# A change to a kernel

A Trainium2 kernel in Tile for eight cores. Each change is traced through the code before it is run; then its result is given, and at the end why.

## The inputs

From the reference program:

~~~python
D_MODEL = 2048
BATCH = 1
SEQ = 256
DEPTH = 1
SSM_WIDTH = D_MODEL // 2
SSM_GROUP = 16
SSM_GROUPS = SSM_WIDTH // SSM_GROUP
SSM_STATE = 64
DT_MIN = 0.001
DT_MAX = 0.1
ATTN_HEADS = 8
HEAD_DIM = 128
ATTN_WIDTH = ATTN_HEADS * HEAD_DIM
MOBA_BLOCK = 256
MOBA_TOPK = 3
Q_BLOCK = 128
REL_BUCKETS = 32
REL_MAX_DIST = 128
D_FF = 4 * D_MODEL
N_MOD = 6
EPS = 1e-6
NEG_INF = -1e30
IN_WIDTH = SSM_WIDTH + 3 * ATTN_WIDTH + 2 * D_MODEL
kernel_name = "hybrid_s5_moba_gated_block"
~~~

The reference program's inputs, by name, type and shape, before any split over the cores:

~~~text
x: bfloat16 [1, 256, 2048]
c: bfloat16 [1, 2048]
rel_bias: bfloat16 [32, 8]
w_ada: bfloat16 [1, 2048, 12288]
b_ada: bfloat16 [1, 12288]
norm_mix_g: bfloat16 [1, 2048]
w_in: bfloat16 [1, 2048, 8192]
ssm_a_re: bfloat16 [1, 64, 64]
ssm_a_im: bfloat16 [1, 64, 64]
ssm_log_dt: bfloat16 [1, 64]
ssm_b_re: bfloat16 [1, 64, 64, 16]
ssm_b_im: bfloat16 [1, 64, 64, 16]
ssm_c_re: bfloat16 [1, 64, 16, 64]
ssm_c_im: bfloat16 [1, 64, 16, 64]
ssm_d: bfloat16 [1, 1024]
w_glu: bfloat16 [1, 1024, 1024]
b_glu: bfloat16 [1, 1024]
w_proj_ssm: bfloat16 [1, 1024, 2048]
w_proj_attn: bfloat16 [1, 1024, 2048]
w_out: bfloat16 [1, 2048, 2048]
norm_mlp_g: bfloat16 [1, 2048]
w_ff1: bfloat16 [1, 2048, 8192]
w_ff2: bfloat16 [1, 8192, 2048]
norm_final_g: bfloat16 [2048]
~~~

## The kernel

This version passes the check below.

~~~python
import math
import numpy as np
import concourse.bass as bass
import concourse.tile as tile
from concourse import mybir
BF = mybir.dt.bfloat16
F32 = mybir.dt.float32
AF = mybir.ActivationFunctionType
OP = mybir.AluOpType
AX = mybir.AxisListType
GROUPS = [list(range(8))]
ALL = ("core_a", "core_b", "hbm")
EPS = 1e-6
MAGIC = 12582912.0
NB = 383
def input_shard_spec():
    return {
        "norm_mix_g": (None, ALL),
        "norm_mlp_g": (None, ALL),
        "ssm_a_re": (None, ALL, None),
        "ssm_a_im": (None, ALL, None),
        "ssm_log_dt": (None, ALL),
        "ssm_b_re": (None, ALL, None, None),
        "ssm_b_im": (None, ALL, None, None),
        "ssm_c_re": (None, ALL, None, None),
        "ssm_c_im": (None, ALL, None, None),
        "ssm_d": (None, ALL),
        "w_glu": (None, None, ALL),
        "b_glu": (None, ALL),
        "w_proj_ssm": (None, None, ALL),
        "w_proj_attn": (None, None, ALL),
        "w_out": (None, None, ALL),
        "w_ff1": (None, None, ALL),
        "w_ff2": (None, ALL, None),
    }
def _consts():
    import ml_dtypes
    parts = {}
    cols = []
    pos = 0
    def put(name, arr):
        nonlocal pos
        full = np.zeros((128, arr.shape[1]), np.float32)
        full[: arr.shape[0]] = arr
        parts[name] = (pos, arr.shape[1])
        cols.append(full)
        pos += arr.shape[1]
    p = np.arange(128)
    put("maskc", (p[:, None] // 16 == np.arange(8)[None, :]).astype(np.float32))
    ms = np.zeros((128, 4, 8), np.float32)
    for s in range(4):
        for i in range(128):
            ms[i, s, 2 * s + i // 64] = 1.0
    put("masks", ms.reshape(128, 32))
    put("ownt", (p[:, None] == 4 * np.arange(32)[None, :]).astype(np.float32))
    put("sameq", (p[:, None] // 4 == p[None, :] // 4).astype(np.float32))
    put("time", np.broadcast_to(np.arange(256, dtype=np.float32)[None, :], (128, 256)))
    put("anti", np.eye(128)[::-1])
    put("mtok", (p[:, None] % 32 == p[None, :] % 32).astype(np.float32))
    rel = np.arange(256)
    nf = np.maximum(rel, 1).astype(np.float32)
    large = 16 + (np.log(nf / np.float32(16)) / np.float32(math.log(8)) * np.float32(16)).astype(np.int32)
    bucket = np.where(rel < 16, rel, np.minimum(large, 31))
    e = np.zeros((33, NB), np.float32)
    for n in range(NB):
        if n <= 255:
            e[bucket[255 - n], n] = 1.0
        else:
            e[32, n] = -1e30
    put("onehot", e)
    return np.concatenate(cols, axis=1).astype(ml_dtypes.bfloat16), parts
def kernel(tc: tile.TileContext, ins: dict, outs: list) -> None:
    from contextlib import ExitStack
    import ml_dtypes
    nc = tc.nc
    V, S, G, PE = nc.vector, nc.scalar, nc.gpsimd, nc.tensor
    carr, cpos = _consts()
    csplit = cpos["anti"][0]
    cdram = nc.inline_tensor(carr, name="kconsts")
    idram = nc.inline_tensor(np.eye(128).astype(ml_dtypes.bfloat16), name="kident")
    wdram = nc.dram_tensor("bias_rows", [1, 384], BF)
    with ExitStack() as st:
        P = st.enter_context(tc.sbuf_pool(name="keep", bufs=1))
        PS = st.enter_context(tc.psum_pool(name="ps", bufs=1))
        def T(shape, dt=BF, name=None, **kw):
            return P.tile(shape, dt, name=name, **kw)
        def mmt(shape, dt=F32, name="mm"):
            return PS.tile(shape, dt, name=name, tag="mm", bufs=5)
        def tpt(shape, dt=BF, name="tp"):
            return PS.tile(shape, dt, name=name, tag="tp", bufs=2)
        misc = PS.tile([128, 512], F32, name="misc")
        modps = misc[:, 0:24].rearrange("p (m e) -> p m e", e=2)
        aall = T([128, 8, 2], F32, "aall")
        ball = T([128, 8, 3], F32, "ball")
        yall = T([128, 8, 256], BF, "yall")
        attall = T([128, 8, 256], BF, "attall")
        ysall = T([128, 8, 256], BF, "ysall")
        mall = T([128, 2, 8, 256], BF, "mall")
        x1all = T([128, 2, 8, 262], BF, "x1all")
        xrall = T([128, 8, 64], BF, "xrall")
        g2all = T([128, 8, 2], F32, "g2all")
        finall = mall[:].rearrange("p h r f -> p (h r f)").rearrange("p (r f) -> p r f", r=8)
        dsts = {
            "a": aall[:],
            "b": ball[:],
            "y": yall[:],
            "att": attall[:],
            "ys": ysall[:],
            "m0": mall[:, 0],
            "m1": mall[:, 1],
            "x0": x1all[:, 0],
            "x1": x1all[:, 1],
            "xr": xrall[:],
            "g2": g2all[:],
            "r0": yall[:],
            "r1": attall[:],
            "fin": finall,
        }
        names = list(dsts)
        cc = st.enter_context(
            tc.collective(replica_groups=GROUPS, shared_outs=[dsts[n] for n in names[:11]], sems=len(names))
        )
        st.enter_context(tc.manual_schedule())
        def xchg(n, src, pat, key):
            dst, sem = dsts[n], cc.sems[names.index(n)]
            inc = cc.remote_dma_broadcast_einops(dst, src, remote_sem=sem, **{key: pat})
            cc.wait_inc(sem, inc, acquire=[dst])
        def gather(n, src):
            xchg(n, src, "R p f -> S p R f", "repeat")
        def scatter(n, src):
            xchg(n, src, "R p S f -> S p R f", "rearrange")
        issued = []
        DEPTH = 4
        def load(out, in_, free=False):
            d = nc.sync.dma_start(out=out, in_=in_)
            if not free and len(issued) >= DEPTH:
                tc.add_manual_dep(
                    d.ins,
                    issued[-DEPTH].ins.name,
                    mybir.DependencyInfo(mybir.DependencyClass.Sync, mybir.DependencyReason.DATA),
                    reason="stream order",
                )
            issued.append(d)
            return d
        def load_k(t, src, nk, step=4, **kw):
            for k in range(0, nk, step):
                load(t[:, k : k + step], src[:, k : k + step], **kw)
        win_src = ins["w_in"][0].rearrange("(k p) n -> p k n", p=128)
        f1src = ins["w_ff1"][0].rearrange("(k p) n -> p k n", p=128)
        f2src = ins["w_ff2"][0].rearrange("(k p) (j h c) -> p k j h c", p=128, j=4, h=2)
        ada, wp, wg, wpj, wf1, wf2 = {}, {}, {}, {}, {}, {}
        def load_ada(m, **kw):
            ada[m] = P.tile([128, 16, 256], BF, name=f"ada{m}", tag="R8", bufs=4)
            load_k(ada[m], wada_src[:, :, bass.ds(pid * 256 + m * 2048, 256)], 16, **kw)
        def load_wp(s, **kw):
            wp[s] = P.tile([128, 16, 128], BF, name=f"wp{s}", tag="W4", bufs=4)
            load_k(wp[s], win_src[:, :, bass.ds(pid * 128 + s * 1024, 128)], 16, **kw)
        def load_wg(s):
            wg[s] = T([128, 16, 256], BF, f"wg{s}", tag=("A8", "E8")[s])
            load_k(wg[s], win_src[:, :, bass.ds(pid * 256 + 4096 + s * 2048, 256)], 16)
        def load_pj(name, src):
            wpj[name] = P.tile([128, 8, 256], BF, name=name, tag="W4", bufs=4)
            load_k(wpj[name], src.rearrange("(k p) n -> p k n", p=128), 8)
        def load_wf1(h):
            if h < 2:
                t = T([128, 16, 256], BF, f"wf1_{h}", tag=("X8", "A8")[h])
                wf1[h] = t[:]
            else:
                if h == 2:
                    load.pair = T([128, 2, 16, 256], BF, "wf1_23", tag="C16")
                wf1[h] = load.pair[:, h - 2]
            load_k(wf1[h], f1src[:, :, h * 256 : (h + 1) * 256], 16)
        def load_wf2(h, j):
            if j % 2 == 0:
                t = P.tile([128, 2, 8, 256], BF, name=f"wf2_{h}_{j}", tag="R8", bufs=4)
                wf2[h, j], wf2[h, j + 1] = t[:, 0], t[:, 1]
            load_k(wf2[h, j], f2src[:, :, j, h], 8)
        sp = nc.sync
        rowsc = T([16, 128], BF, "rowsc")
        sp.dma_start(out=rowsc[:], in_=ins["c"][0].rearrange("(k p) -> k p", p=128))
        identt = T([128, 128], BF, "identt")
        S.dma_start(out=identt[:], in_=idram[:, :])
        ident = identt[:]
        xin = T([128, 2, 2048], BF, "xin", tag="A8")
        def load_x(q, b):
            load(
                xin[:, b, q * 1024 : (q + 1) * 1024],
                ins["x"][0, b * 128 : (b + 1) * 128, q * 1024 : (q + 1) * 1024],
                free=True,
            )
        load_x(0, 0)
        load_x(0, 1)
        rowsB = T([8, 128], BF, "rowsB")
        rowsD = T([4, 128], BF, "rowsD")
        ldt = T([4, 2], BF, "ldt")
        cnat = T([128, 2, 64], BF, "cnat")
        bnat = T([128, 2, 4, 16], BF, "bnat")
        rowsA = T([14, 128], BF, "rowsA")
        G.dma_start(out=ldt[:], in_=ins["ssm_log_dt"][0].rearrange("(s l) -> s l", l=2))
        G.dma_start(out=rowsB[0:4, :], in_=ins["ssm_a_re"][0].rearrange("(s l) n -> s (l n)", l=2))
        G.dma_start(out=rowsB[4:8, :], in_=ins["ssm_a_im"][0].rearrange("(s l) n -> s (l n)", l=2))
        cb = T([128, carr.shape[1]], BF, "cb")
        G.dma_start(out=cb[:, 0:csplit], in_=cdram[:, 0:csplit])
        S.dma_start(out=rowsA[12:14, :], in_=ins["norm_mix_g"][0].rearrange("(j p) -> j p", p=128))
        half = T([128, 2], F32, "half")
        V.memset(half[:], -0.5)
        actw = T([128, 1], F32, "actw")
        S.activation(actw[:], half[:, 0:1], AF.Exp)
        pid = nc.partition_id()
        wada_src = ins["w_ada"][0].rearrange("(k p) n -> p k n", p=128)
        xtk = T([128, 512], BF, "xtk")
        sp.dma_start(out=xtk[:], in_=ins["x"][0, bass.ds(pid * 32, 32), :].rearrange("t (q c) -> (t q) c", q=4))
        load_ada(1, free=True)
        bada = ins["b_ada"][0].rearrange("(m f) -> m f", f=2048)
        for j in range(2):
            S.dma_start(out=rowsA[6 * j : 6 * j + 6, :], in_=bada[:, bass.ds(pid * 256 + j * 128, 128)])
        load_x(1, 0)
        load_x(1, 1)
        load_ada(0, free=True)
        for i, n in enumerate(("ssm_b_re", "ssm_b_im")):
            G.dma_start(out=bnat[:, i], in_=ins[n][0].rearrange("(s l) n p -> (l n) s p", l=2))
        for i, n in enumerate(("ssm_c_re", "ssm_c_im")):
            G.dma_start(out=cnat[:, i], in_=ins[n][0].rearrange("g p n -> (g p) n"))
        load_wp(0)
        tbl = T([33, 1], BF, "tbl")
        V.memset(tbl[:], 1.0)
        sp.dma_start(out=tbl[0:32, :], in_=ins["rel_bias"][:, bass.ds(pid, 1)])
        sp.dma_start(out=rowsD[0:2, :], in_=ins["norm_mlp_g"][0].rearrange("(j p) -> j p", p=128))
        load_wp(1)
        sp.dma_start(out=rowsD[2:3, :], in_=ins["b_glu"][:, :])
        sp.dma_start(out=rowsD[3:4, :], in_=ins["ssm_d"][:, :])
        load_wp(2)
        load_wp(3)
        load(cb[:, csplit:], cdram[:, csplit:])
        load_wg(0)
        load_wg(1)
        wglu = T([128, 8, 128], BF, "wglu")
        load(wglu[:], ins["w_glu"][0].rearrange("(k p) n -> p k n", p=128))
        def C(name, nr=128):
            o, w = cpos[name]
            return cb[0:nr, o : o + w]
        onesf = T([128, 128], F32, "onesf")
        V.memset(onesf[:], 1.0)
        onesb = T([128, 1], BF, "onesb")
        V.memset(onesb[:], 1.0)
        hpi = T([128, 1], F32, "hpi")
        V.memset(hpi[:], math.pi / 2)
        wbs = T([1, 384], BF, "wbs")
        V.memset(wbs[:], 0.0)
        hh = T([128, 16, 516], BF, "hh", tag="C16")
        hT, hL = hh[:, :, 0:258], hh[:, :, 258:516]
        V.memset(hL[:, :, 256:258], 0.0)
        warmt = T([128, 256], BF, "warmt")
        V.memset(warmt[:], 0.0)
        identf = T([128, 128], F32, "identf")
        V.tensor_copy(identf[:], ident)
        def warm(n):
            w = mmt([128, 256], F32, "warm")
            for _ in range(n):
                PE.matmul(w[:], warmt[:, 0:128], warmt[:], start=True, stop=True)
        pt = tpt([128, 16], BF, "cT")
        PE.transpose(pt[:], rowsc[:], ident[0:16, 0:16])
        colsC = T([128, 16], F32, "colsC")
        V.tensor_copy(colsC[:], pt[:])
        th = T([128, 16], F32, "csig")
        S.activation(th[:], colsC[:], AF.Tanh, scale=0.5)
        V.tensor_scalar(th[:], th[:], 0.5, 0.5, OP.mult, OP.add)
        cact = T([128, 16, 2], BF, "cact")
        V.tensor_tensor(th[:], th[:], colsC[:], OP.mult)
        V.tensor_copy(cact[:, :, 0], th[:])
        V.tensor_tensor(cact[:, :, 1], th[:], cact[:, :, 0], OP.subtract)
        dtr = T([4, 2, 64], F32, "dtr")
        S.activation(dtr[:], ldt[:].unsqueeze(2).broadcast_to([4, 2, 64]), AF.Exp)
        ptb = tpt([128, 8], BF, "rowsBT")
        PE.transpose(ptb[:], rowsB[:], ident[0:8, 0:8])
        dps = misc[:, 32:36]
        PE.transpose(dps, dtr[:].rearrange("s l n -> s (l n)"), identf[0:4, 0:4])
        colsB = T([128, 8], F32, "colsB")
        V.tensor_copy(colsB[:], ptb[:])
        areT, aimT = colsB[:, 0:4], colsB[:, 4:8]
        dtT = T([128, 4], F32, "dtT")
        V.tensor_copy(dtT[:], dps)
        mag = T([128, 4], F32, "mag")
        fr = T([128, 4], F32, "fr")
        tmp4 = T([128, 4], F32, "tmp4")
        V.tensor_tensor(mag[:], dtT[:], areT, OP.mult)
        V.tensor_tensor(fr[:], dtT[:], aimT, OP.mult)
        V.tensor_scalar(fr[:], fr[:], 1.0 / (2 * math.pi), None, OP.mult)
        V.tensor_scalar(tmp4[:], fr[:], MAGIC, MAGIC, OP.add, OP.subtract)
        V.tensor_tensor(fr[:], fr[:], tmp4[:], OP.subtract)
        S.activation(mag[:], mag[:], AF.Exp)
        abs4 = T([128, 4], F32, "abs4")
        V.scalar_tensor_tensor(abs4[:], fr[:], -1.0, fr[:], OP.mult, OP.max)
        xT = T([128, 16, 256], BF, "xT", tag="X8")
        def x_transpose(b, q, eng):
            tp = tpt([128, 8, 128], BF, "xTp")
            for i in range(8):
                k = q * 8 + i
                PE.transpose(tp[:, i], xin[:, b, k * 128 : (k + 1) * 128], ident)
            dst = xT[:, q * 8 : q * 8 + 8, b * 128 : (b + 1) * 128]
            if eng is S:
                S.copy(dst, tp[:])
            else:
                V.tensor_copy(dst, tp[:])
        def hi_part(k, eng):
            ak = aall[:, k // 2, k % 2 : k % 2 + 1]
            if eng is S:
                S.mul(hT[:, k, 0:256], xT[:, k], ak)
            else:
                V.tensor_scalar(hT[:, k, 0:256], xT[:, k], ak, None, OP.mult)
        def lo_part(k):
            f = P.tile([128, 256], F32, name="hf", bufs=3)
            S.mul(f[:], xT[:, k], aall[:, k // 2, k % 2 : k % 2 + 1])
            G.tensor_tensor(hL[:, k, 0:256], f[:], hT[:, k, 0:256], OP.subtract)
        modc = T([128, 6, 2], F32, "modc")
        def mod(m):
            for j in range(2):
                for k in range(16):
                    PE.matmul(
                        modps[:, 2 * m + j],
                        ada[m][:, k, j * 128 : (j + 1) * 128],
                        cact[:, k],
                        start=(k == 0),
                        stop=(k == 15),
                    )
        def mod_out(m):
            V.tensor_tensor(modc[:, m], modps[:, 2 * m : 2 * m + 2, 0], badaT[:, m], OP.add)
            V.tensor_tensor(modc[:, m], modps[:, 2 * m : 2 * m + 2, 1], modc[:, m], OP.add)
        x_transpose(0, 0, V)
        ab = T([128, 2, 4], F32, "ab")
        S.activation(ab[:, 1], fr[:], AF.Sin, scale=6.283185)
        S.activation(ab[:, 0], abs4[:], AF.Sin, scale=-6.283185, bias=hpi[:])
        x_transpose(1, 0, S)
        ph = T([128, 4, 256], F32, "ph", tag="G4")
        for s in range(4):
            S.mul(ph[:, s], C("time"), fr[:, s : s + 1])
        sameq = T([128, 128], F32, "sameq")
        V.tensor_copy(sameq[:], C("sameq"))
        pta = tpt([128, 14], BF, "rowsAT")
        PE.transpose(pta[:], rowsA[:], ident[0:14, 0:14])
        colsA = T([128, 14], F32, "colsA")
        V.tensor_copy(colsA[:], pta[:])
        badaT = colsA[:, 0:12].rearrange("p (j m) -> p m j", j=2)
        gmixT = T([128, 2], F32, "gmixT")
        V.tensor_scalar(gmixT[:], colsA[:, 12:14], math.sqrt(2048), None, OP.mult)
        abar = T([128, 2, 4], F32, "abar")
        V.tensor_tensor(abar[:], ab[:], mag[:].unsqueeze(1).broadcast_to([128, 2, 4]), OP.mult)
        den = T([128, 4], F32, "den")
        tmp5 = T([128, 4], F32, "tmp5")
        pre = T([128, 4], F32, "pre")
        fre = T([128, 4], F32, "fre")
        fim = T([128, 4], F32, "fim")
        V.tensor_tensor(den[:], areT, areT, OP.mult)
        V.tensor_tensor(tmp4[:], aimT, aimT, OP.mult)
        V.tensor_scalar(pre[:], abar[:, 0], 1.0, None, OP.subtract)
        V.tensor_tensor(fim[:], abar[:, 1], areT, OP.mult)
        V.tensor_tensor(den[:], den[:], tmp4[:], OP.add)
        V.tensor_tensor(fre[:], pre[:], areT, OP.mult)
        V.tensor_tensor(tmp5[:], pre[:], aimT, OP.mult)
        V.reciprocal(den[:], den[:])
        V.tensor_tensor(tmp4[:], abar[:, 1], aimT, OP.mult)
        V.tensor_tensor(fim[:], fim[:], tmp5[:], OP.subtract)
        V.tensor_tensor(fre[:], fre[:], tmp4[:], OP.add)
        V.tensor_tensor(fim[:], fim[:], den[:], OP.mult)
        V.tensor_tensor(fre[:], fre[:], den[:], OP.mult)
        bb = T([128, 2, 4, 16], F32, "bb")
        bt = T([128, 2, 4, 16], F32, "bt")
        fre_b = fre[:].unsqueeze(2).broadcast_to([128, 4, 16])
        fim_b = fim[:].unsqueeze(2).broadcast_to([128, 4, 16])
        V.tensor_tensor(bb[:, 0], bnat[:, 0], fre_b, OP.mult)
        V.tensor_tensor(bt[:, 0], bnat[:, 1], fim_b, OP.mult)
        V.tensor_tensor(bb[:, 1], bnat[:, 1], fre_b, OP.mult)
        V.tensor_tensor(bt[:, 1], bnat[:, 0], fim_b, OP.mult)
        V.tensor_tensor(bb[:, 0], bb[:, 0], bt[:, 0], OP.subtract)
        V.tensor_tensor(bb[:, 1], bb[:, 1], bt[:, 1], OP.add)
        asend = T([128, 2], F32, "asend")
        mod(1)
        mod_out(1)
        V.scalar_tensor_tensor(asend[:, 0:2], modc[:, 1], 1.0, gmixT[:], OP.add, OP.mult)
        gather("a", asend[:])
        msk = C("masks").rearrange("p (s g) -> p s g", s=4)
        bpad = T([128, 2, 4, 8, 16], BF, "bpad", tag="L2")
        for i in range(2):
            (V, G)[i].tensor_tensor(
                bpad[:, i],
                bb[:, i].unsqueeze(2).broadcast_to([128, 4, 8, 16]),
                msk.unsqueeze(3).broadcast_to([128, 4, 8, 16]),
                OP.mult,
            )
        x_transpose(0, 1, V)
        junk = T([128, 512], BF, "junk")
        sst = T([128, 1], F32, "sst")
        S.activation(junk[:], xtk[:], AF.Square, accum_out=sst[:])
        x_transpose(1, 1, S)
        bsend = T([128, 3], F32, "bsend")
        PE.matmul(misc[:, 36:37], sameq[:], sst[:], start=True, stop=True)
        V.tensor_scalar(sst[:], misc[:, 36:37], 2048 * EPS, None, OP.add)
        G.tensor_tensor(bsend[:, 2:3], sst[:], half[:, 0:1], OP.pow)
        BT = T([128, 2, 4, 128], BF, "BT")
        tb_ = tpt([128, 8, 128], BF, "tB")
        for i in range(2):
            for s in range(4):
                PE.transpose(tb_[:, i * 4 + s], bpad[:, i, s].rearrange("p g c -> p (g c)"), ident)
        S.copy(BT[:].rearrange("p i s c -> p (i s) c"), tb_[:])
        rd = T([128, 4, 256], F32, "rd", tag="H4")
        V.tensor_scalar(rd[:], ph[:], MAGIC, MAGIC, OP.add, OP.subtract)
        V.tensor_tensor(rd[:], ph[:], rd[:], OP.subtract)
        sins = T([128, 4, 2, 256], BF, "sins")
        cosT = T([128, 4, 256], BF, "cosT")
        S.activation(sins[:, :, 0], rd[:], AF.Sin, scale=6.283185)
        S.activation(sins[:, :, 1], rd[:], AF.Sin, scale=-6.283185)
        cpad = T([128, 2, 8, 64], BF, "cpad", tag="K2")
        for i in range(2):
            G.tensor_tensor(
                cpad[:, i],
                cnat[:, i].unsqueeze(1).broadcast_to([128, 8, 64]),
                C("maskc").unsqueeze(2).broadcast_to([128, 8, 64]),
                OP.mult,
            )
        for k in range(8):
            hi_part(k, V)
        warm(9)
        mod(0)
        mod_out(0)
        V.tensor_copy(bsend[:, 0:2], modc[:, 0])
        gather("b", bsend[:])
        for k in range(8, 16):
            hi_part(k, V)
        tc_ = tpt([128, 8, 128], BF, "tC")
        for i in range(2):
            for s in range(4):
                PE.transpose(
                    tc_[:, i * 4 + s], cpad[:, i].rearrange("p g n -> p (g n)")[:, s * 128 : (s + 1) * 128], ident
                )
        CR = T([128, 4, 128], BF, "CR")
        CIn = T([128, 4, 128], BF, "CIn")
        S.copy(CR[:], tc_[:, 0:4])
        S.mul(CIn[:], tc_[:, 4:8], -1.0)
        cp = T([128, 4, 256], F32, "cp", tag="I4")
        V.scalar_tensor_tensor(cp[:], rd[:], -1.0, rd[:], OP.mult, OP.max)
        S.activation(cosT[:], cp[:], AF.Sin, scale=-6.283185, bias=hpi[:])
        def proj(w, nm, cols=slice(0, 128)):
            ps = mmt([128, 258], F32, nm)
            for k in range(16):
                PE.matmul(ps[:], w[:, k, cols], hT[:, k], start=(k == 0), stop=(k == 15))
            return ps
        def bias_col(ps, nm, mul):
            t = P.tile([128, 1], F32, name=nm, tag="bcol", bufs=8)
            V.tensor_scalar(t[:], ps[:, 256:257], ps[:, 257:258], mul, OP.add, OP.mult)
            return t
        uf = T([128, 256], F32, "uf", tag="f1", bufs=2)
        uT = T([128, 256], BF, "uT")
        ups = mmt([128, 256], F32, "u")
        for k in range(16):
            PE.matmul(ups[:], wp[0][:, k], hT[:, k, 0:256], start=(k == 0), stop=(k == 15))
        msel = T([128, 8, 32], F32, "msel")
        V.tensor_tensor(
            msel[:],
            ball[:, :, 2:3].broadcast_to([128, 8, 32]),
            C("ownt").unsqueeze(1).broadcast_to([128, 8, 32]),
            OP.mult,
        )
        rb1 = T([128, 256], F32, "rb1")
        rb1q = T([128, 256], F32, "rb1q")
        PE.matmul(misc[:, 128:384], onesf[:], msel[:].rearrange("p r t -> p (r t)"), start=True, stop=True)
        S.copy(rb1[:], misc[:, 128:384])
        G.tensor_scalar(rb1q[:], rb1[:], 128 ** -0.5, None, OP.mult)
        ballf = ball[:, :, 0:2]
        hTr = hT.rearrange("p (r j) c -> p r j c", j=2)
        V.tensor_copy(hTr[:, :, :, 256], ballf)
        V.tensor_tensor(hTr[:, :, :, 257], ballf, hTr[:, :, :, 256], OP.subtract)
        ubp = misc[:, 40:42]
        for k in range(16):
            PE.matmul(ubp, wp[0][:, k], hT[:, k, 256:258], start=(k == 0), stop=(k == 15))
        V.tensor_tensor(uf[:], ups[:], rb1[:], OP.mult)
        ub = P.tile([128, 1], F32, name="ub", tag="bcol", bufs=8)
        V.tensor_scalar(ub[:], ubp[:, 0:1], ubp[:, 1:2], None, OP.add)
        V.tensor_scalar(uT[:], uf[:], ub[:], None, OP.add)
        zz = T([128, 4, 2, 256], BF, "zz", tag="G4")
        bus, t1s = {}, {}
        def ssm_in(s):
            bu = mmt([128, 2, 256], F32, "bu")
            for i in range(2):
                PE.matmul(bu[:, i], BT[:, i, s], uT[:], start=True, stop=True)
            b = P.tile([128, 2, 256], BF, name="bus", bufs=4)
            S.copy(b[:], bu[:])
            bus[s] = b
        fronts, rots = {}, {}
        def rot_front(s):
            b = bus[s]
            t1 = P.tile([128, 2, 256], BF, name="t1", bufs=2)
            t2 = P.tile([128, 2, 256], BF, name="t2", bufs=2)
            V.tensor_tensor(t1[:], b[:], cosT[:, s].unsqueeze(1).broadcast_to([128, 2, 256]), OP.mult)
            V.tensor_tensor(t2[:, 0], b[:, 1], sins[:, s, 0], OP.mult)
            V.tensor_tensor(t2[:, 1], b[:, 0], sins[:, s, 1], OP.mult)
            fronts[s] = t1, t2
        def rot_add(s):
            t1, t2 = fronts[s]
            V.tensor_tensor(t1[:], t1[:], t2[:], OP.add)
        def rot_scan(s):
            for i in range(2):
                V.tensor_tensor_scan(
                    zz[:, s, i],
                    mag[:, s : s + 1].broadcast_to([128, 256]),
                    fronts[s][0][:, i],
                    0.0,
                    OP.mult,
                    OP.add,
                )
        def rot_back(s):
            p1 = P.tile([128, 2, 256], BF, name="p1", bufs=2)
            p2 = P.tile([128, 2, 256], BF, name="p2", bufs=2)
            V.tensor_tensor(p1[:], zz[:, s], cosT[:, s].unsqueeze(1).broadcast_to([128, 2, 256]), OP.mult)
            V.tensor_tensor(p2[:], zz[:, s], sins[:, s], OP.mult)
            rots[s] = p1, p2
        yps = None
        def ssm_out(s, pp):
            p1, p2 = pp
            for n, (l, r) in enumerate(((CR, p1[:, 0]), (CIn, p1[:, 1]), (CR, p2[:, 1]), (CIn, p2[:, 0]))):
                PE.matmul(yps[:], l[:, s], r, start=(s == 0 and n == 0), stop=(s == 3 and n == 3))
        for k in range(6):
            lo_part(k)
        for s in range(4):
            ssm_in(s)
        ptd = tpt([128, 4], BF, "rowsDT")
        PE.transpose(ptd[:], rowsD[:], ident[0:4, 0:4])
        colsD = T([128, 4], F32, "colsD")
        S.copy(colsD[:], ptd[:])
        gmlpT, bgluT, dskT = colsD[:, 0:2], colsD[:, 2:3], colsD[:, 3:4]
        bgh = T([128, 1], F32, "bgh")
        S.mul(bgh[:], bgluT, 0.5)
        for k in range(6, 16):
            lo_part(k)
        qps = mmt([128, 258], F32, "q")
        for k in range(16):
            PE.matmul(qps[:], wp[1][:, k], hT[:, k], start=(k == 0), stop=False)
        rot_front(0)
        rot_add(0)
        rot_front(1)
        rot_scan(0)
        rot_add(1)
        rot_back(0)
        kps = mmt([128, 258], F32, "k")
        for k in range(16):
            PE.matmul(kps[:], wp[2][:, k], hT[:, k], start=(k == 0), stop=False)
        yps = mmt([128, 256], F32, "yps")
        ssm_out(0, rots[0])
        rot_front(2)
        rot_scan(1)
        rot_add(2)
        rot_back(1)
        vps = proj(wp[3], "v")
        ssm_out(1, rots[1])
        vT = T([128, 256], BF, "vT")
        V.tensor_tensor(vT[:], vps[:, 0:256], rb1[:], OP.mult)
        vb2 = bias_col(vps, "vb2", 2.0)
        rot_front(3)
        rot_scan(2)
        rot_add(3)
        rot_back(2)
        for ps, w in ((qps, wp[1]), (kps, wp[2])):
            for k in range(16):
                PE.matmul(ps[:], w[:, k], hL[:, k], start=False, stop=(k == 15))
        vtp = tpt([128, 2, 128], BF, "vtp")
        for b in range(2):
            PE.transpose(vtp[:, b], vT[:, b * 128 : (b + 1) * 128], ident)
        vv = T([128, 2, 128], BF, "vv")
        S.copy(vv[:], vtp[:])
        ssm_out(2, rots[2])
        rot_scan(3)
        rot_back(3)
        ssm_out(3, rots[3])
        PE.matmul(misc[0:1, 128 : 128 + NB], tbl[:, :], C("onehot", 33), start=True, stop=True)
        V.tensor_copy(wbs[:, 0:NB], misc[0:1, 128 : 128 + NB])
        G.dma_start(out=wdram[:, :], in_=wbs[:])
        yf = T([128, 256], F32, "yf", tag="f1", bufs=2)
        V.scalar_tensor_tensor(yf[:], uT[:], dskT, yps[:], OP.mult, OP.add)
        yg = T([128, 256], BF, "yg")
        S.activation(yg[:], yf[:], AF.Gelu_apprx_tanh)
        gather("y", yg[:])
        gb = T([128, 256], BF, "gb")
        G.dma_start(out=gb[:], in_=bass.AP(wdram, 0, [[1, 128], [1, 256]]))
        load_pj("wpa", ins["w_proj_attn"][0])
        load_ada(2)
        load_ada(4)
        load_pj("wps", ins["w_proj_ssm"][0])
        xown = T([128, 2, 256], BF, "xown")
        load(xown[:], ins["x"][0].rearrange("(b p) d -> p b d", p=128)[:, :, bass.ds(pid * 256, 256)])
        load_pj("wout0", ins["w_out"][0, 0:1024, :])
        load_pj("wout1", ins["w_out"][0, 1024:2048, :])
        load_ada(3)
        for h in range(4):
            load_wf1(h)
        load_ada(5)
        for h in range(2):
            for j in range(4):
                load_wf2(h, j)
        gfin = T([128, 512], BF, "gfin")
        for j in range(4):
            load(
                gfin[j * 32 : (j + 1) * 32, :],
                ins["norm_final_g"][j * 512 : (j + 1) * 512].unsqueeze(0).broadcast_to([32, 512]),
            )
        def split_hi_lo(ps, rb, mul, nm):
            f = T([128, 256], F32, nm + "f", tag="f1", bufs=2)
            hi = T([128, 256], BF, nm + "h")
            lo = T([128, 256], BF, nm + "l")
            bc = bias_col(ps, nm + "b", mul)
            V.tensor_tensor(f[:], ps[:, 0:256], rb[:], OP.mult)
            S.activation(hi[:], f[:], AF.Identity, bias=bc[:])
            V.scalar_tensor_tensor(lo[:], f[:], bc[:], hi[:], OP.add, OP.subtract)
            return hi, lo
        sig = T([128, 2, 2, 256], F32, "sig", tag="H4")
        def gate(s, j):
            ps = proj(wg[s], "gate", slice(j * 128, (j + 1) * 128))
            gz = P.tile([128, 256], F32, name="gz", bufs=2)
            gc = bias_col(ps, "gc", 0.5)
            V.tensor_tensor(gz[:], ps[:, 0:256], rb1[:], OP.mult)
            S.activation(sig[:, s, j], gz[:], AF.Tanh, bias=gc[:], scale=0.5)
        qH, qL = split_hi_lo(qps, rb1q, 128 ** -0.5, "q")
        kH, kL = split_hi_lo(kps, rb1, 1.0, "k")
        gate(0, 0)
        pT = T([128, 3, 128], BF, "pT")
        ptp = tpt([128, 3, 128], BF, "ptp")
        sps, pes = [], []
        for qb in range(2):
            nk = 128 * (qb + 1)
            sp = mmt([128, 256], F32, "score")
            qs = slice(qb * 128, (qb + 1) * 128)
            PE.matmul(sp[:, 0:nk], C("anti"), gb[:, 256 - nk : 256], start=True, stop=False)
            PE.matmul(sp[:, 0:nk], qH[:, qs], kH[:, 0:nk], start=False, stop=False)
            PE.matmul(sp[:, 0:nk], qH[:, qs], kL[:, 0:nk], start=False, stop=False)
            PE.matmul(sp[:, 0:nk], qL[:, qs], kH[:, 0:nk], start=False, stop=True)
            sps.append(sp)
        for qb in range(2):
            nk = 128 * (qb + 1)
            sp = sps[qb]
            nm = P.tile([128, 1], F32, name="nm", bufs=2)
            V.reduce_max(nm[:], sp[:, 0:nk], axis=AX.X)
            V.tensor_scalar(nm[:], nm[:], -1.0, None, OP.mult)
            pe = P.tile([128, 256], BF, name="pe", bufs=2)
            rsum = P.tile([128, 1], F32, name="rsum", bufs=2)
            S.activation(pe[:, 0:nk], sp[:, 0:nk], AF.Exp, bias=nm[:], accum_out=rsum[:])
            pes.append((pe, rsum))
        gate(0, 1)
        for qb in range(2):
            nk = 128 * (qb + 1)
            pe, rsum = pes[qb]
            V.reciprocal(rsum[:], rsum[:])
            V.tensor_scalar(pe[:, 0:nk], pe[:, 0:nk], rsum[:], None, OP.mult)
            for kb in range(qb + 1):
                PE.transpose(ptp[:, qb + kb], pe[:, kb * 128 : (kb + 1) * 128], ident)
        V.tensor_copy(pT[:], ptp[:])
        ops = mmt([128, 256], F32, "oT")
        PE.matmul(ops[:, 0:128], vv[:, 0], pT[:, 0], start=True, stop=True)
        PE.matmul(ops[:, 128:256], vv[:, 0], pT[:, 1], start=True, stop=False)
        PE.matmul(ops[:, 128:256], vv[:, 1], pT[:, 2], start=False, stop=True)
        att = T([128, 256], BF, "att")
        S.activation(att[:], ops[:], AF.Identity, bias=vb2[:], scale=2.0)
        gather("att", att[:])
        gate(1, 0)
        zg = mmt([128, 256], F32, "zg")
        for k in range(8):
            PE.matmul(zg[:], wglu[:, k], yall[:, k], start=(k == 0), stop=(k == 7))
        sg = T([128, 256], F32, "sg", tag="f1", bufs=2)
        S.activation(sg[:], zg[:], AF.Tanh, bias=bgh[:], scale=0.5)
        ys = T([128, 256], BF, "ys")
        V.scalar_tensor_tensor(ys[:], sg[:], 1.0, yg[:], OP.add, OP.mult)
        gather("ys", ys[:])
        gate(1, 1)
        xoT = T([128, 2, 256], BF, "xoT")
        xop = tpt([128, 2, 256], BF, "xop")
        for j in range(2):
            for b in range(2):
                PE.transpose(xop[:, j, b * 128 : (b + 1) * 128], xown[:, b, j * 128 : (j + 1) * 128], ident)
        S.copy(xoT[:], xop[:])
        mb = T([128, 2, 256], F32, "mb", tag="K2")
        ma = T([128, 2, 256], F32, "ma", tag="L2")
        mg = T([128, 2, 256], BF, "mg")
        for j in range(2):
            pb = mmt([128, 256], F32, "pb")
            for k in range(8):
                PE.matmul(
                    pb[:], wpj["wpa"][:, k, j * 128 : (j + 1) * 128], attall[:, k], start=(k == 0), stop=(k == 7)
                )
            V.scalar_tensor_tensor(mb[:, j], sig[:, 1, j], 1.0, pb[:], OP.add, OP.mult)
        for j in range(2):
            pa = mmt([128, 256], F32, "pa")
            for k in range(8):
                PE.matmul(
                    pa[:], wpj["wps"][:, k, j * 128 : (j + 1) * 128], ysall[:, k], start=(k == 0), stop=(k == 7)
                )
            V.scalar_tensor_tensor(ma[:, j], sig[:, 0, j], 1.0, pa[:], OP.add, OP.mult)
            V.tensor_tensor(mg[:, j], ma[:, j], mb[:, j], OP.add)
            gather(f"m{j}", mg[:, j])
        mod(2)
        mod_out(2)
        g1q = T([128, 2], F32, "g1q")
        V.tensor_scalar(g1q[:], modc[:, 2], 0.25, None, OP.mult)
        x1 = T([128, 2, 256], F32, "x1", tag="I4")
        xr = T([128, 8, 2, 32], BF, "xr")
        sq = T([128, 2, 256], BF, "sq")
        pay = T([128, 2, 262], BF, "pay")
        V.memset(pay[:, :, 257:258], 0.0)
        pos = []
        def out_proj(j, h):
            for r in range(8):
                k = 2 * r + h
                PE.matmul(
                    pos[j][:],
                    wpj[f"wout{k // 8}"][:, k % 8, j * 128 : (j + 1) * 128],
                    mall[:, h, r],
                    start=(h == 0 and r == 0),
                    stop=(h == 1 and r == 7),
                )
        for j in range(2):
            pos.append(mmt([128, 256], F32, "po"))
            out_proj(j, 0)
        for j in range(2):
            out_proj(j, 1)
            V.scalar_tensor_tensor(x1[:, j], pos[j][:], g1q[:, j : j + 1], xoT[:, j], OP.mult, OP.add)
            S.activation(sq[:, j], x1[:, j], AF.Square)
        mod(4)
        mod_out(4)
        a2 = T([128, 2], F32, "a2")
        V.scalar_tensor_tensor(a2[:], modc[:, 4], 1.0, gmlpT, OP.add, OP.mult)
        mod(3)
        mod_out(3)
        V.tensor_copy(pay[:, :, 256], modc[:, 3])
        ssp = misc[:, 32:36].rearrange("p (j b) -> p j b", b=2)
        for j in range(2):
            for b in range(2):
                PE.matmul(ssp[:, j, b : b + 1], sq[:, j, b * 128 : (b + 1) * 128], onesb[:], start=True, stop=True)
            V.tensor_scalar(pay[:, j, 0:256], x1[:, j], a2[:, j : j + 1], None, OP.mult)
            V.tensor_copy(pay[:, j, 258:260], ssp[:, j])
            V.tensor_tensor(pay[:, j, 260:262], ssp[:, j], pay[:, j, 258:260], OP.subtract)
            gather(f"x{j}", pay[:, j])
        for j in range(2):
            S.copy(xr[:, :, j, :], x1[:, j].rearrange("p (s t) -> p s t", s=8))
        scatter("xr", xr[:].rearrange("p s j t -> p s (j t)"))
        def rsq(ap):
            w = ap.shape[1]
            G.tensor_scalar(ap, ap, 2048 * EPS, None, OP.add)
            G.tensor_tensor(ap, ap, half[:, 0:w], OP.pow)
        ssr = T([128, 2, 2], F32, "ssr")
        xrg = T([128, 4, 4, 32], BF, "xrg")
        fT = T([128, 8, 256], BF, "fT")
        def ff1(zp, m, hs):
            for h in hs:
                for r in range(8):
                    k = 2 * r + h
                    PE.matmul(
                        zp[:],
                        wf1[m // 2][:, k, (m % 2) * 128 : (m % 2) * 128 + 128],
                        x1all[:, h, r, 0:257],
                        start=(h == 0 and r == 0),
                        stop=(h == 1 and r == 7),
                    )
        def ff1_out(m, zp):
            fz = P.tile([128, 256], F32, name="fz", bufs=2)
            c2 = P.tile([128, 1], F32, name="c2", bufs=2)
            V.tensor_copy(c2[:], zp[:, 256:257])
            V.tensor_tensor(fz[:], zp[:, 0:256], rbc[:], OP.mult)
            V.tensor_scalar(fz[:], fz[:], c2[:], 0.0, OP.add, OP.max)
            S.activation(fT[:, m], fz[:], AF.Square)
        zps = [mmt([128, 257], F32, "zf") for _ in range(4)]
        for m in range(4):
            ff1(zps[m], m, (0,))
        for j in range(2):
            V.reduce_sum(
                ssr[:, j], x1all[:, j, :, 258:262].rearrange("p r (l t) -> p t r l", l=2), axis=AX.XY
            )
        V.tensor_tensor(ssr[:, 0], ssr[:, 0], ssr[:, 1], OP.add)
        rsq(ssr[:, 0])
        dgt = T([128, 2, 128], F32, "dgt")
        for b in range(2):
            V.tensor_scalar(dgt[:, b], identf[:], ssr[:, 0, b : b + 1], math.sqrt(2048), OP.mult, OP.mult)
        ff1(zps[0], 0, (1,))
        PE.matmul(misc[:, 128:384], onesf[:], dgt[:].rearrange("p b t -> p (b t)"), start=True, stop=True)
        rbc = T([128, 256], F32, "rbc")
        S.copy(rbc[:], misc[:, 128:384])
        ff1_out(0, zps[0])
        for m in range(1, 4):
            ff1(zps[m], m, (1,))
            ff1_out(m, zps[m])
        for m in range(4, 8):
            zp = mmt([128, 257], F32, "zf")
            ff1(zp, m, (0, 1))
            ff1_out(m, zp)
        xv = xrall[:].rearrange("p (j o) (i t) -> p o i j t", o=2, i=2)
        for g in range(4):
            G.tensor_copy(xrg[:, g], xv[:, g // 2, g % 2])
        mod(5)
        mod_out(5)
        gather("g2", modc[:, 5])
        gfs = T([128, 512], F32, "gfs")
        G.tensor_scalar(gfs[:], gfin[:], math.sqrt(2048), None, OP.mult)
        mtokf = T([128, 128], F32, "mtokf")
        G.tensor_copy(mtokf[:], C("mtok"))
        sendt = T([128, 2, 8, 2, 4, 32], BF, "sendt", tag="E8")
        tiles = [(h, j, gl) for h in range(2) for j in range(4) for gl in range(2)]
        def ff2_mm(ps, h, j, gl, ks):
            for k in ks:
                PE.matmul(
                    ps[:],
                    wf2[h, j][:, k, gl * 128 : gl * 128 + 128],
                    fT[:, k],
                    start=(k == 0),
                    stop=(k == 7),
                )
        def ff2_out(n, ps, h, j, gl):
            m = j * 4 + 2 * h + gl
            dst = sendt[:, h, :, gl, j, :]
            s2 = g2all[:, m // 2, m % 2 : m % 2 + 1]
            srcv = ps[:].rearrange("p (s t) -> p s t", s=8)
            if n % 2:
                S.mul(dst, srcv, s2)
            else:
                V.tensor_scalar(dst, srcv, s2, None, OP.mult)
        first = []
        for n in range(3):
            ps = mmt([128, 256], F32, "f2")
            ff2_mm(ps, *tiles[n], range(7))
            first.append(ps)
        for n in range(3):
            ff2_mm(first[n], *tiles[n], range(7, 8))
            ff2_out(n, first[n], *tiles[n])
        for n in range(3, 16):
            ps = mmt([128, 256], F32, "f2")
            ff2_mm(ps, *tiles[n], range(8))
            ff2_out(n, ps, *tiles[n])
            if n % 8 == 7:
                h = n // 8
                scatter(f"r{h}", sendt[:, h].rearrange("p s g j t -> p s (g j t)"))
        fp = mmt([128, 4, 128], F32, "fp")
        rv = [yall, attall]
        for g in range(4):
            h, gl = g // 2, g % 2
            PE.matmul(fp[:, g], xrg[:, g].rearrange("p j t -> p (j t)"), ident, start=True, stop=False)
            for r in range(8):
                PE.matmul(
                    fp[:, g], rv[h][:, r, gl * 128 : (gl + 1) * 128], ident, start=False, stop=(r == 7)
                )
        fpf = fp[:].rearrange("p g c -> p (g c)")
        ssf = T([128, 1], F32, "ssf")
        junk3 = T([128, 512], BF, "junk3")
        S.activation(junk3[:], fpf, AF.Square, accum_out=ssf[:])
        ssq = misc[:, 36:37]
        PE.matmul(ssq, mtokf[:], ssf[:], start=True, stop=True)
        rsf = T([128, 1], F32, "rsf")
        V.tensor_copy(rsf[:], ssq)
        rsq(rsf[:])
        fo = T([128, 512], BF, "fo")
        V.scalar_tensor_tensor(fo[:], fpf, rsf[:], gfs[:], OP.mult, OP.mult)
        gather("fin", fo[:])
        ov = outs[0][0].rearrange("(r t) (j c) -> j t r c", t=32, j=4)
        for j in range(4):
            eng = nc.sync if j % 2 else nc.scalar
            eng.dma_start(out=ov[j], in_=finall[j * 32 : (j + 1) * 32])
~~~

## The check

Each version is built for the chip and then run in the instruction-level simulator with its race detector on. The run must end, and the outputs must be finite and agree with the reference within bounds. A version can fail by a data race, a semaphore race, a deadlock, NaN or inf, wrong values, a read of memory that it has not written, or a refusal by the build. The simulator fills memory that was never written with NaN and refuses most reads of bytes that still belong to an earlier tile. Tile gives a tile its slot at its first write; tiles of one tag take their slots in the order in which the code first writes them, while other ready work may be reordered; a deadlock over slots is found when the kernel is built.

## Change 1, to the kernel above

~~~diff
--- before.py
+++ after.py
@@ -309,7 +309,7 @@
             else:
                 V.tensor_scalar(hT[:, k, 0:256], xT[:, k], ak, None, OP.mult)
         def lo_part(k):
-            f = P.tile([128, 256], F32, name="hf", bufs=3)
+            f = P.tile([128, 256], F32, name="hf", bufs=4)
             S.mul(f[:], xT[:, k], aall[:, k // 2, k % 2 : k % 2 + 1])
             G.tensor_tensor(hL[:, k, 0:256], f[:], hT[:, k, 0:256], OP.subtract)
         modc = T([128, 6, 2], F32, "modc")
@@ -436,9 +436,6 @@
         CIn = T([128, 4, 128], BF, "CIn")
         S.copy(CR[:], tc_[:, 0:4])
         S.mul(CIn[:], tc_[:, 4:8], -1.0)
-        cp = T([128, 4, 256], F32, "cp", tag="I4")
-        V.scalar_tensor_tensor(cp[:], rd[:], -1.0, rd[:], OP.mult, OP.max)
-        S.activation(cosT[:], cp[:], AF.Sin, scale=-6.283185, bias=hpi[:])
         def proj(w, nm, cols=slice(0, 128)):
             ps = mmt([128, 258], F32, nm)
             for k in range(16):
@@ -462,16 +459,22 @@
         )
         rb1 = T([128, 256], F32, "rb1")
         rb1q = T([128, 256], F32, "rb1q")
-        PE.matmul(misc[:, 128:384], onesf[:], msel[:].rearrange("p r t -> p (r t)"), start=True, stop=True)
-        S.copy(rb1[:], misc[:, 128:384])
-        G.tensor_scalar(rb1q[:], rb1[:], 128 ** -0.5, None, OP.mult)
         ballf = ball[:, :, 0:2]
         hTr = hT.rearrange("p (r j) c -> p r j c", j=2)
         V.tensor_copy(hTr[:, :, :, 256], ballf)
         V.tensor_tensor(hTr[:, :, :, 257], ballf, hTr[:, :, :, 256], OP.subtract)
+        for k in range(4):
+            lo_part(k)
+        cp = T([128, 4, 256], F32, "cp", tag="I4")
+        V.scalar_tensor_tensor(cp[:], rd[:], -1.0, rd[:], OP.mult, OP.max)
+        S.activation(cosT[:], cp[:], AF.Sin, scale=-6.283185, bias=hpi[:])
+        warm(8)
         ubp = misc[:, 40:42]
         for k in range(16):
             PE.matmul(ubp, wp[0][:, k], hT[:, k, 256:258], start=(k == 0), stop=(k == 15))
+        PE.matmul(misc[:, 128:384], onesf[:], msel[:].rearrange("p r t -> p (r t)"), start=True, stop=True)
+        S.copy(rb1[:], misc[:, 128:384])
+        G.tensor_scalar(rb1q[:], rb1[:], 128 ** -0.5, None, OP.mult)
         V.tensor_tensor(uf[:], ups[:], rb1[:], OP.mult)
         ub = P.tile([128, 1], F32, name="ub", tag="bcol", bufs=8)
         V.tensor_scalar(ub[:], ubp[:, 0:1], ubp[:, 1:2], None, OP.add)
@@ -518,8 +521,6 @@
             p1, p2 = pp
             for n, (l, r) in enumerate(((CR, p1[:, 0]), (CIn, p1[:, 1]), (CR, p2[:, 1]), (CIn, p2[:, 0]))):
                 PE.matmul(yps[:], l[:, s], r, start=(s == 0 and n == 0), stop=(s == 3 and n == 3))
-        for k in range(6):
-            lo_part(k)
         for s in range(4):
             ssm_in(s)
         ptd = tpt([128, 4], BF, "rowsDT")
@@ -529,7 +530,7 @@
         gmlpT, bgluT, dskT = colsD[:, 0:2], colsD[:, 2:3], colsD[:, 3:4]
         bgh = T([128, 1], F32, "bgh")
         S.mul(bgh[:], bgluT, 0.5)
-        for k in range(6, 16):
+        for k in range(4, 16):
             lo_part(k)
         qps = mmt([128, 258], F32, "q")
         for k in range(16):
~~~

### Trace

1. The hunks, in order:
 - Hunk 1: `hf` goes from `bufs=3` to `bufs=4`, one more [128,256] F32 slot in `keep`.
 - Hunk 2: the `cp`/`cosT` block leaves its old place (`cp` in tag I4, `rd` read from H4).
 - Hunk 3: the `rb1` matmul, copy and `rb1q` move behind `ubp`. `lo_part(0..3)`, the `cp` block and `warm(8)` come in before `ubp`, `warm(8)` touching tag mm.
 - Hunk 4: the old `lo_part` loop over 0..5 goes.
 - Hunk 5: the later loop becomes 4..15.

2. Loop coverage. Indices 0..3 run early and 4..15 late, 16 in all, each once. The readers of `hL` are the later q/k matmuls with `stop=(k == 15)`. The trip k=0 reads `xT[:,0]`, `aall[:,0,0:1]` and `hT[:,0,0:256]`, all written before by `hi_part(0)`. The trip k=3 uses `aall[:,1,1:2]`, and k=15 uses `aall[:,7,1:2]`. GpSimd has only SBUF operands. Closed.

3. Does moving `cosT` leave a reader early? Its first reader is `rot_front(0)`, after `ssm_in`. `rd` lives in H4 until `sig` is first written at `gate(0, 0)`. `cp` is first in I4, with `x1` much later. `hpi` is set by memset. Closed.

4. Does the `misc` bank lose a partial sum? `ubp` = `misc[:,40:42]` runs start at k=0 and stop at k=15. The `rb1` matmul, with start=True, now follows. The Trainium skill (PSUM) says `first_mm` clears bits over the bank, not data. The `ubp` group is complete and its data stays for `ub`. Mod columns 0:24 have been read by `mod_out(0)`. Engine accesses to the one `misc` tensor get dependencies from Tile. Closed.

5. Can the mm tag (5 slots) deadlock? Its order is now warm, u, warm, bu0..bu3, q, k, yps, v. The second warm has no reader and ends with its own matmuls. u is released by `uf`, which needs `rb1`, whose PE matmul precedes `ssm_in`. Each bu is released by an ACT copy into one of 4 `bus` slots. No release needs a later PE instruction blocked on a slot. Slot 4 of `hf` feeds GpSimd subtracts that depend on nothing later. `rb1q` on GpSimd stands behind four subtracts whose inputs are ready. No cycle.

6. Does hunk 1 fit? Every tile is in one pool, so tags add. Each slot is padded to 32 B per partition; sizes in bytes.
 - Exchange buffers: 64+96+3·4096+8192+8384+1024+64 = 30112.
 - R8 32768, W4 16384, A8/E8/X8 24576, C16 max(16512,16384)=16512: sum 120352.
 - Seven 256 B row/ident/nat tiles and `ldt` 32: 122176. `cb` has 1095 columns, 2190 padded to 2208: 124384.
 - half/actw/tbl 96, xtk 1024, wglu 2048: 127552. onesf, onesb, hpi, wbs, warmt, identf 2368: 129920.
 - colsC, csig, cact, dtr, colsB 736, five [128,4] tiles 160: 130816.
 - Old hf 3072: 133888. modc, ab 96, G4 4096, sameq 512, colsA/gmixT/abar 128, five more 160, bb/bt 1024, asend 32: 139936.
 - L2 2048, junk/sst/bsend 1088, BT 2048, H4 4096, sins/cosT 6144, K2 2048, CR/CIn 2048, I4 4096: 163552.
 - bcol 8·32=256, f1 2048, uT 512, msel/rb1/rb1q 3072: 169440. bus 4096, t1/t2 4096, p1/p2 4096: 181728.
 - colsD/bgh 64, vT/vv 1024, yg/gb 1024, xown/gfin 2048, q/k hi/lo 2048, gz 2048: 189984.
 - pT 768, nm 64, pe 1024, rsum 64, att/ys 1024, xoT/mg 2048, g1q 32: 195008.
 - xr/sq 2048, pay 1056, a2/ssr 64, xrg 1024, fT 4096, fz 2048, c2 64: 205408.
 - dgt/rbc 2048, gfs 2048, mtokf 512, ssf/rsf 64, junk3/fo 2048: 212128.

7. The Trainium skill (SBUF) gives 224 KiB active less 16 KiB descriptor scratch, 208 KiB = 212992 B. The earlier version at 212128 leaves 864 B, consistent with its passing. The new `hf` slot adds 1024 B: 213152, over by 160 B. No tag was shrunk or dropped in the diff to pay for it; `cp` keeps I4. The remaining doubt is padding: without rounding, the small tiles save about 1030 B and the sum would fit.

8. Weighing: ordering, slots and PSUM close. The only fault is the fourth `hf` buffer, which overruns the partition by 160 B on the padded count. It is met at build, before any run. The forecast is that the build refuses for lack of SBUF space, with the narrow margin as the uncertainty.

Verdict before the run: the build refuses it (chance of passing: 24 in 100).

### Result

The version was refused by the build.

~~~text
ValueError: Not enough space for pool "keep" with 208.15625 kb per partition, max_allocated=0 in MemoryType.SB. There was 207.8740234375 kb per partition left
Pool allocated at kernel.py:98
~~~

## Trying a fix

Steps 6 and 7 found it: the message's 208.15625 KB for `keep` is their 213152 B, raised by `hf`'s fourth slot. Only 207.8740234375 KB, 212863 B, is left, so 289 B must go. `junk` and `junk3` are write-only outputs; sharing their slot keeps all four `hf` buffers.

~~~diff
--- before.py
+++ after.py
@@ -389,5 +389,5 @@
             )
         x_transpose(0, 1, V)
-        junk = T([128, 512], BF, "junk")
+        junk = T([128, 512], BF, "junk", tag="J1")
         sst = T([128, 1], F32, "sst")
         S.activation(junk[:], xtk[:], AF.Square, accum_out=sst[:])
@@ -845,5 +845,5 @@
         fpf = fp[:].rearrange("p g c -> p (g c)")
         ssf = T([128, 1], F32, "ssf")
-        junk3 = T([128, 512], BF, "junk3")
+        junk3 = T([128, 512], BF, "junk3", tag="J1")
         S.activation(junk3[:], fpf, AF.Square, accum_out=ssf[:])
         ssq = misc[:, 36:37]
~~~

One [128,512] BF slot of 1024 B goes, leaving 212128 B, or 207.15625 KB, 735 B under the limit. The new slot wait is between the two `S.activation` squares: `junk` has no reader and is written long before `junk3`, so no cycle arises. The remaining risk is a fault in the moved `misc` matmuls or `warm(8)` that the size refusal hid; the trace's ordering and slot steps make that small. Chance of passing: 93 in 100.

The patched version passed the check.

The run confirms that 1024 B off the pool is enough, and that the change's new order, four `hf` slots included, passes the check; the patched version was not run on a chip. The patch cures the fault. It gives up no overlap, since both squares run on ScalarE in order, and takes back no part of the change. `xtk` and `fo`, also [128,512] BF with separate lives, could share a slot instead.

## Why change 1 failed

The deciding rule is the pool's sum, counted from the code and matched to the byte by the message: every tag reserves `bufs` slots of its largest tile, padded to 32 B, and the tags add up against the room that the build reports. Before the change 735 B of spare room protected these lines. `cp` keeps I4 and `warm(8)` allocates in PSUM, so only `hf` moved the sum.

On a chip. The build refuses this version, so no program exists and nothing reaches a chip.

The trace in hindsight. The forecast was right, and by the real cause. Steps 6 and 7 decided it, and the total of step 6 recounts correctly.

Step 7 is false in its limit: "208 KiB = 212992 B" is not the room the builder had, which was 212863 B. Hence "leaves 864 B" should be 735 B, and "over by 160 B" should be 289 B; step 8 repeats the 160 B.

The result settles the padding doubt. The unpadded sum, about 1030 B lower, would have fitted, but the builder reported the padded total.

The closings of steps 2 to 5 on coverage, `cosT`, `misc` and the mm slots agree with the code, but two supporting sentences are wrong. In step 2, `hi_part(0)` writes only `hT[:, 0, 0:256]`; `xT[:, 0]` comes from `x_transpose` and `aall` from `gather("a", asend[:])`. In step 4, `mod_out(0)` reads only `misc` columns 0:4; `mod_out(1)` has read 4:8, and the mod columns 8:24 are not yet written at that point. Neither slip changes a closing. The first build stopped at the pool's size and tested none of those closings; the patched version keeps the moved lines, and its pass bears them out together.

To carry over. When a change raises `bufs` on a tag, enlarges a tag's largest tile or adds a tile in a nearly full SBUF pool, add up every tag in bytes with 32 B padding and look for a tile dropped or shared in exchange. Treat the rounded 208 KiB as an upper figure, since the room here was 129 B less.
